# A change to a kernel

A Trainium2 kernel in Tile. Each change is traced through the code before it is run; then its result is given, and at the end why.

## The inputs

From the reference program:

~~~python
D_MODEL = 1024
BATCH = 1
SEQ = 1024
DEPTH = 1
HEAD_DIM = 64
D_A = D_MODEL // 4
D_B = 3 * D_MODEL // 8
D_C = 3 * D_MODEL // 8
D_MIX = D_A + D_B + D_C
N_HEADS_A = D_A // HEAD_DIM
N_BLOCKS_B = D_B // HEAD_DIM
N_HEADS_C = D_C // HEAD_DIM
CHUNK = 128
CONV_B = 4
LRU_C = 8.0
LORA_W = 64
LORA_A = 64
LORA_G = 128
D_FF = 2816
CONV_FF = 3
N_MOD = 6
EPS = 1e-6
LN_EPS = 1e-5
GN_EPS = 64e-5
P_A = 2 * D_A
P_B = 2 * D_B
P_C = 3 * D_C + LORA_W + LORA_A + LORA_G
P_IN = P_A + P_B + P_C
_first_inputs = first_inputs
_narrow_inputs = first_inputs
CHUNK_2 = 64
D_MIX_2 = D_MODEL
S5_WIDTH = D_MIX_2 // 2
S5_GROUP = 16
S5_GROUPS = S5_WIDTH // S5_GROUP
S5_STATE = 64
S5_DT_MIN = 0.001
S5_DT_MAX = 0.1
RET_WIDTH = D_MIX_2 - S5_WIDTH
RET_HEADS = 4
RET_DV = RET_WIDTH // RET_HEADS
RET_DK = RET_DV // 2
D_IN = S5_WIDTH + 2 * RET_HEADS * RET_DK + 2 * RET_WIDTH
CONV_W = 3
ROPE_BASE = 10000.0
DEEPNORM_ALPHA = (2.0 * DEPTH) ** 0.25
DEEPNORM_BETA = (8.0 * DEPTH) ** -0.25
def setup_inputs(seed=0):
    out = dict(first_inputs(seed))
    for name, value in second_inputs(seed + 1).items():
        if name != "x":
            out[name + "_2"] = value
    return out
def setup_inputs(seed=0):
    import zlib
    import numpy as np
    out = dict(_drawn_inputs(seed))
    spreads = {}
    factors = {'rwkv_k_k': 2.694, 's5_lambda_re_2': 3.237, 's5_glu_b_2': 8.0, 's5_out_gain_2': 4.303}
    for name, (base, spread) in spreads.items():
        noise = np.random.default_rng([zlib.crc32(name.encode()), seed]).standard_normal(out[name].shape)
        drawn = base * np.exp(spread * noise) if base else spread * noise
        out[name] = __import__('jax').numpy.asarray(drawn.astype(out[name].dtype))
    for name, factor in factors.items():
        out[name] = (out[name] * factor).astype(out[name].dtype)
    return out
~~~

## The kernel

This version passes the check below. Parts that the changes do not touch are left out, as marked.

~~~python
import math
from contextlib import ExitStack
import numpy as np
import concourse.bass as bass
from concourse import mybir
F32 = mybir.dt.float32
F32R = mybir.dt.float32r
AF = mybir.ActivationFunctionType
ALU = mybir.AluOpType
PSUM = bass.MemoryType.PSUM
DRAM = bass.MemoryType.DRAM
P = 128
D = 1024
S = 1024
T = 512
KT = 8
FF = 22
GROUPS = [4, 4, 4, 4, 4, 2]
EPS = 1e-6
LN_EPS = 1e-5
GN_EPS = 64e-5
DECAY = -math.exp(-0.5)
ALPHA = 2.0 ** 0.25
_PAR = [
# ... lines 25 to 29 left out
    ("s5_d_2", 4), ("s5_glu_b_2", 4), ("s5_out_gain_2", 4), ("ret_gn_gain_2", 4),
    ("ln1_g_2", 8), ("ln1_b_2", 8), ("ffn_conv_w_2", 66), ("ffn_conv_b_2", 22),
    ("ln2_g_2", 8), ("ln2_b_2", 8),
]
PAR = {}
# ... lines 35 to 38 left out
NPAR = _o
def _constants():
# ... lines 41 to 44 left out
    def put(name, a):
        off[name] = (sum(c.shape[1] for c in cols), a.shape[1])
        cols.append(np.ascontiguousarray(a.astype(f)))
    put("ident", np.eye(P))
    head = (i[:, None] // 64) == (i[None, :] // 64)
    put("ones", np.ones((P, P)))
    put("hones", head * 1.0)
    put("center", np.eye(P) - head / 64.0)
# ... lines 53 to 66 left out
    put("causal", (i[:, None] <= i[None, :]) * 1.0)
    sm = np.ones((P, 64))
    sm[:, 0] = 0.0
    put("scanm", sm)
# ... lines 71 to 73 left out
def _retention():
    f = np.float64
    g = np.log1p(-(2.0 ** (-5.0 - np.arange(4, dtype=f))))
    s, t = np.arange(P)[:, None, None], np.arange(P)[None, None, :]
    keep = (s // 64) <= (t // 64)
    mask = np.where(keep, np.exp(np.abs(t - s) * g[None, :, None]), 0.0) / 8
    gh = np.repeat(g, 32)
    xi = np.exp((np.arange(P)[None, :] + 1.0) * gh[:, None])
    zeta = np.exp((127.0 - np.arange(P))[:, None] * gh[None, :]) / 8
    return np.concatenate([mask.reshape(P, 512), xi, zeta, np.exp(128.0 * gh)[:, None]], 1).astype(np.float32)
def _rope():
    f = np.float32
    fr = np.power(f(10000.0), -np.arange(32, dtype=f) / f(32)).astype(f)
    a = (np.arange(S, dtype=f)[None, :] * np.tile(fr, 4)[:, None]).astype(f)
    return np.stack([np.cos(a), np.sin(a)]).astype(f)
RETC = _retention()
ROPE = _rope()
CONST, COFF = _constants()
def _fm(v):
    return np.ascontiguousarray(np.asarray(v).reshape(-1, P).T)
def _wtiles(w, order):
    k = w.shape[0] // P
    t = w.reshape(k, P, w.shape[1] // P, P).transpose(2, 1, 0, 3)
    return np.ascontiguousarray(t[order]).reshape(len(order), P, k * P)
def _down(w):
    out = []
    a = 0
    for gs in GROUPS:
        fw = 1024 // gs
        blk = w[a * P:(a + gs) * P].reshape(gs, P, D // fw, fw).transpose(2, 1, 0, 3)
        out.append(blk.reshape(D // fw, P, 1024))
        a += gs
    return np.ascontiguousarray(np.concatenate(out, 0))
WIN_C = [19, 20, 13, 14, 15, 10, 16, 11, 17, 12, 18]
WIN_U = [0, 1]
WIN_B = [4, 5, 6, 7, 8, 9]
def layout(inp):
    g = {k: np.asarray(v) for k, v in inp.items()}
    A = {}
# ... lines 113 to 121 left out
    A["w_mod"] = np.ascontiguousarray(g["w_mod"][0])
    w = g["w_in"][0]
    A["w_in"] = _wtiles(w, WIN_C + WIN_U + WIN_B)
    A["w_inv"] = np.ascontiguousarray(
        w[:, 256:512].reshape(2, 4, P, 256).transpose(0, 2, 1, 3)).reshape(2, P, 1024)
# ... lines 127 to 166 left out
class K:
    def __init__(self, tc, A, ctx, dbg=None):
        self.tc, self.nc, self.A, self.ctx = tc, tc.nc, A, ctx
        self.dbgs = dbg or {}
        pool = lambda name, bufs=1, **k: ctx.enter_context(tc.tile_pool(name=name, bufs=bufs, **k))
        self.cst = pool("cst")
        self.xp = pool("xp", 10)
        self.ap = pool("ap", 32)
        self.wp = pool("wp", 3)
        self.gp = pool("gp", 5)
        self.mp = pool("mp", 8)
        self.dp = pool("dp", space=DRAM)
# ... lines 179 to 181 left out
        self.par_t = self.cst.tile([P, NPAR], F32, name="par")
        self.con_t = self.cst.tile([P, CONST.shape[1]], F32, name="con")
# ... lines 184 to 186 left out
    def par(self, name, j=0, n=1):
        o, k = PAR[name]
        return self.par_t[:, o + j:o + j + n]
    def con(self, name):
        o, k = COFF[name]
        return self.con_t[:, o:o + k]
    def small(self, n, name):
        return self.cst.tile([P, n], F32, name=name, tag=name)
    def m2(self, name="m2", w=512, dt=F32):
        return self.mp.tile([P, 520], dt, name=name, tag="m2")[:, 0:w]
    def m4(self, name="m4"):
        return self.mp.tile([P, 1024], F32, name=name, tag="m4", bufs=6)
    def mt(self, w, name, bufs=2):
        return self.mp.tile([P, w], F32, name=name, tag=name, bufs=bufs)
    def x4(self, n, w=512):
        return self.mp.tile([P, 520], F32, name=f"x4{n}", tag=f"x4{n}", bufs=1)[:, 0:w]
    def ps(self, name="px"):
        return self.px.tile([P, 512], F32, name=name, tag="px")
    def pmm(self, name="pm"):
        return self.pm.tile([P, 512], F32, name=name, tag="pm")
    def dram(self, shape, name):
        return self.dp.tile(shape, F32, name=name, tag=name)
    def dbg(self, name, ap):
        if name in self.dbgs:
            self.nc.sync.dma_start(self.dbgs[name], ap)
    def unit(self, src):
        nc = self.nc
        raw = self.wp.tile([P, 1024], F32, name="wr", tag="wr", bufs=2)
        nc.sync.dma_start(raw, src)
        h = self.wp.tile([P, 1024], F32R, name="wh", tag="wh")
        l = self.wp.tile([P, 1024], F32R, name="wl", tag="wl")
        nc.scalar.copy(h, raw)
        nc.vector.tensor_sub(l, raw, h.bitcast(F32))
        return h, l
    def split(self, src):
        nc = self.nc
        h = self.ap.tile([P, T], F32R, name="ah", tag="a")
        l = self.ap.tile([P, T], F32R, name="al", tag="a")
        nc.scalar.copy(h, src)
        nc.vector.tensor_sub(l, src, h.bitcast(F32))
        return h, l
    def mm3(self, ps, w, x, start, stop):
        mm = self.nc.tensor.matmul
        mm(ps, w[1], x[0], start=start, stop=False)
        mm(ps, w[0], x[1], start=False, stop=False)
        mm(ps, w[0], x[0], start=False, stop=stop)
    def gemm(self, u, xs, ps=None):
        ps = self.pmm() if ps is None else ps
        n = len(xs)
        for k, x in enumerate(xs):
            sl = slice(k * P, k * P + P)
            self.mm3(ps, (u[0][:, sl], u[1][:, sl]), x, k == 0, k == n - 1)
        return ps
    def rstd(self, sq, eps, n=1024.0):
        nc = self.nc
        ps = self.ps("st")
        for b in range(4):
            nc.tensor.matmul(ps[:, b:b + 1], sq[:, b * P:b * P + P], self.con("ones")[:, 0:1], start=True, stop=True)
        r = self.mt(4, "rs")
        nc.vector.tensor_scalar(r, ps[:, 0:4], 1.0 / n, eps, op0=ALU.mult, op1=ALU.add)
        nc.scalar.sqrt(r, r)
        nc.vector.reciprocal(r, r)
        dg = self.gp.tile([P, T], F32, name="dg", tag="cv")
        for b in range(4):
            nc.vector.tensor_scalar(dg[:, b * P:b * P + P], self.con("ident"), r[:, b:b + 1], None, op0=ALU.mult)
        pb = self.ps("rb")
        nc.tensor.matmul(pb, self.con("ones"), dg, start=True, stop=True)
        rb = self.gp.tile([P, T], F32, name="rb", tag="rb", bufs=1)
        nc.scalar.copy(rb, pb)
        return rb
    def sumsq(self, tiles):
        nc = self.nc
        acc = self.gp.tile([P, T], F32, name="sq", tag="sq", bufs=1)
        for k, x in enumerate(tiles):
            if k == 0:
                nc.scalar.square(acc, x)
            else:
                t = self.gp.tile([P, T], F32, name="sqt", tag="cv")
                nc.scalar.square(t, x)
                nc.vector.tensor_add(acc, acc, t)
        return acc
    def norm_mod(self, tiles, G, SH):
        nc = self.nc
        rb = self.rstd(self.sumsq(tiles), EPS)
        out = []
        for k, x in enumerate(tiles):
            t = self.gp.tile([P, T], F32, name="nt", tag="cv")
            nc.vector.scalar_tensor_tensor(t, x, G[:, k:k + 1], rb, op0=ALU.mult, op1=ALU.mult)
            h = self.ap.tile([P, T], F32R, name="ah", tag="a")
            l = self.ap.tile([P, T], F32R, name="al", tag="a")
            nc.scalar.activation(h, t, AF.Identity, bias=SH[:, k:k + 1])
            nc.vector.scalar_tensor_tensor(l, t, SH[:, k:k + 1], h.bitcast(F32), op0=ALU.add, op1=ALU.subtract)
            out.append((h, l))
        return out
    def mod_init(self):
        nc = self.nc
        self.cact = self.small(8, "cact")
        nc.scalar.activation(self.cact, self.par("c", 0, 8), AF.Silu)
        self.mod = self.small(48, "mod")
    def mod_chunk(self, m, eng):
        nc = self.nc
        acc = self.m4("macc")
        for k in range(KT):
            raw = self.wp.tile([P, 1024], F32, name="wm", tag="wr", bufs=2)
            nc.sync.dma_start(raw, self.A["w_mod"][k * P:k * P + P, m * 1024:(m + 1) * 1024])
            c = self.cact[:, k:k + 1]
            if k == 0:
                nc.vector.tensor_scalar(acc, raw, c, None, op0=ALU.mult)
            else:
                nc.vector.scalar_tensor_tensor(acc, raw, c, acc, op0=ALU.mult, op1=ALU.add)
            yield
        ps = self.ps("mod")
        for f in range(8):
            nc.tensor.matmul(ps[:, f:f + 1], acc[:, f * P:f * P + P], self.con("ones")[:, 0:1], start=True, stop=True)
        nc.vector.tensor_add(self.mod[:, m * 8:m * 8 + 8], ps[:, 0:8], self.par("b_mod", m * 8, 8))
        yield
    def gain(self, norm, sc, name):
        g = self.small(8, name)
        self.nc.vector.scalar_tensor_tensor(g, self.mod[:, sc * 8:sc * 8 + 8], 1.0, self.par(norm, 0, 8), op0=ALU.add, op1=ALU.mult)
        return g
    def consts1(self):
        nc, A = self.nc, self.A
        ld = lambda name, w: (lambda t: (nc.sync.dma_start(t, A[name]), t)[1])(self.cst.tile([P, w], F32, name=name, tag=name))
        self.sguw = ld("sgu_w", 512)
        self.sgub = ld("sgu_b", 256)
        self.gates = ld("gates", 768)
        self.lora = ld("lora", 768)
        w4 = self.sguw.rearrange("p (h t) -> p h t", h=4)
        nc.vector.tensor_mul(w4, w4, self.con("causal").unsqueeze(1).to_broadcast((P, 4, P)))
        for q in range(2):
            ps = self.ps("rsw")
            for h in range(2):
                nc.tensor.matmul(ps[64 * h:64 * h + 64, 0:P], self.con("ones")[:, 0:64], w4[:, 2 * q + h, :], start=True, stop=True)
            nc.vector.scalar_tensor_tensor(self.sgub[:, q * P:q * P + P], ps[:, 0:P], self.par("sgu_ln_b", q),
                                           self.sgub[:, q * P:q * P + P], op0=ALU.mult, op1=ALU.add)
        self.mu1 = self.small(11, "mu1")
        nc.vector.tensor_scalar(self.mu1, self.par("rwkv_mu", 0, 11), -1.0, 1.0, op0=ALU.mult, op1=ALU.add)
        self.ka1 = self.small(3, "ka1")
        nc.vector.tensor_scalar(self.ka1, self.par("rwkv_k_a", 0, 3), -1.0, 1.0, op0=ALU.mult, op1=ALU.add)
        lam = self.par("lru_lambda", 0, 3)
        a = self.small(3, "spa")
        nc.scalar.activation(a, lam, AF.Abs)
        nc.scalar.activation(a, a, AF.Exp, scale=-1.0)
        nc.scalar.activation(a, a, AF.Ln, bias=1.0)
        b = self.small(3, "spb")
        nc.vector.tensor_scalar(b, lam, -1.0, 0.0, op0=ALU.mult, op1=ALU.max)
        self.sp8 = self.small(3, "sp8")
        nc.vector.tensor_add(a, a, b)
        nc.vector.tensor_scalar(self.sp8, a, 8.0, None, op0=ALU.mult)
        self.sp8n = self.small(3, "sp8n")
        nc.vector.tensor_scalar(self.sp8n, a, -8.0, None, op0=ALU.mult)
        self.tail_c = self.small(11, "tail_c")
        self.tail_x = self.small(9, "tail_x")
        self.h_lru = self.small(3, "h_lru")
        self.state = [self.small(64, f"st{j}") for j in range(3)]
        for j in range(3):
            nc.vector.memset(self.state[j], 0.0)
        self.ttf = [self.small(512, f"ttf{n}") for n in range(2)]
        for n in range(2):
            nc.gpsimd.memset(self.ttf[n], 0.0)
        self.tails = {}
    def conv(self, ps, taps, bias, tail, half, out):
        nc = self.nc
        n = len(taps)
        nc.scalar.activation(out, ps, AF.Identity, bias=bias, scale=taps[0])
        for d in range(1, n):
            nc.vector.scalar_tensor_tensor(out[:, d:], ps[:, :T - d], taps[d], out[:, d:], op0=ALU.mult, op1=ALU.add)
            if half:
                nc.vector.scalar_tensor_tensor(out[:, 0:d], tail[:, n - 1 - d:n - 1], taps[d], out[:, 0:d], op0=ALU.mult, op1=ALU.add)
        if not half:
            nc.scalar.copy(tail, ps[:, T - n + 1:T])
    def w_in(self, half, hs):
        nc, A = self.nc, self.A
        pd = self.dram([22, P, T], f"p{half}")
        self.pd = getattr(self, "pd", {})
        self.pd[half] = pd
        for i, tl in enumerate(WIN_C):
            ps = self.gemm(self.unit(A["w_in"][i]), hs)
            o = self.gp.tile([P, T], F32, name="pc", tag="cv")
            j = tl - 10
            nc.scalar.activation(o, ps, AF.Copy, scale=self.mu1[:, j:j + 1])
            mu = self.par("rwkv_mu", j)
            nc.vector.scalar_tensor_tensor(o[:, 1:], ps[:, :T - 1], mu, o[:, 1:], op0=ALU.mult, op1=ALU.add)
            if half:
                nc.vector.scalar_tensor_tensor(o[:, 0:1], self.tail_c[:, j:j + 1], mu, o[:, 0:1], op0=ALU.mult, op1=ALU.add)
            else:
                nc.scalar.copy(self.tail_c[:, j:j + 1], ps[:, T - 1:T])
            nc.sync.dma_start(pd[j], o)
            yield
        uv = [self.unit(A["w_inv"][n]) for n in range(2)]
        for b2 in range(2):
            ps = self.pmm()
            for b in range(2):
                sl = slice((2 * b2 + b) * P, (2 * b2 + b + 1) * P)
                for k in range(KT):
                    u, kk = uv[k // 4], k % 4
                    x = (hs[k][0][:, sl], hs[k][1][:, sl])
                    w = (u[0][:, kk * 256:kk * 256 + 256], u[1][:, kk * 256:kk * 256 + 256])
                    o = ps[:, b * 256:b * 256 + 256]
                    nc.tensor.matmul(o, x[1], w[0], start=k == 0, stop=False)
                    nc.tensor.matmul(o, x[0], w[1], start=False, stop=False)
                    nc.tensor.matmul(o, x[0], w[0], start=False, stop=k == KT - 1)
            v = self.gp.tile([P, T], F32, name="pv", tag="cv")
            nc.scalar.activation(v, ps, AF.Gelu_apprx_tanh)
            nc.sync.dma_start(pd[13 + b2], v)
            yield
        for n in range(2):
            ps = self.gemm(self.unit(A["w_in"][11 + n]), hs)
            u = self.gp.tile([P, T], F32, name="pu", tag="cv")
            nc.scalar.activation(u, ps, AF.Gelu_apprx_tanh)
            nc.sync.dma_start(pd[11 + n], u)
            yield
        for n in range(6):
            ps = self.gemm(self.unit(A["w_in"][13 + n]), hs)
            o = self.gp.tile([P, T], F32, name="pb", tag="cv")
            if n < 3:
                taps = [self.par("lru_conv_w", 3 * (3 - d) + n) for d in range(4)]
                self.conv(ps, taps, self.par("lru_conv_b", n), self.tail_x[:, 3 * n:3 * n + 3], half, o)
            else:
                nc.scalar.activation(o, ps, AF.Gelu_apprx_tanh)
            nc.sync.dma_start(pd[15 + n], o)
            yield
    def take(self, half, j, name="pt"):
        t = self.m2(name)
        self.nc.sync.dma_start(t, self.pd[half][j])
        return t
    def sgu(self, half, put):
        nc = self.nc
        w4 = self.sguw.rearrange("p (h t) -> p h t", h=4)
        vs = []
        for b2 in range(2):
            v = self.take(half, 13 + b2, "sv")
            vv = v.rearrange("p (b d) -> p b d", b=2)
            for b in range(2):
                st = self.mt(6, "bst")
                mv = self.mt(2, "bmv")
                nc.vector.bn_stats(st, vv[:, b])
                nc.vector.bn_aggr(mv, st)
                rr = self.mt(1, "brs")
                nc.vector.tensor_scalar(rr, mv[:, 1:2], LN_EPS, None, op0=ALU.add)
                nc.scalar.sqrt(rr, rr)
                nc.vector.reciprocal(rr, rr)
                nc.vector.tensor_scalar(vv[:, b], vv[:, b], mv[:, 0:1], rr, op0=ALU.subtract, op1=ALU.mult)
            vs.append(vv)
            yield
        for q in range(2):
            u = self.take(half, 11 + q, "su")
            ps = self.ps("sg")
            for n in range(4):
                for h in range(2):
                    hd = 2 * q + h
                    nc.tensor.matmul(ps[64 * h:64 * h + 64, n * P:n * P + P], vs[n // 2][:, n % 2, hd * 64:hd * 64 + 64],
                                     w4[:, hd, :], start=True, stop=True)
            t = self.m2("st")
            t3, p3 = (a.rearrange("p (n t) -> p n t", n=4) for a in (t, ps))
            nc.vector.scalar_tensor_tensor(t3, p3, self.par("sgu_ln_g", q),
                                           self.sgub[:, q * P:q * P + P].unsqueeze(1).to_broadcast((P, 4, P)),
                                           op0=ALU.mult, op1=ALU.add)
            nc.vector.tensor_mul(t, t, u)
            put(q, t)
            yield
    def lru(self, half, put):
        nc = self.nc
        for j in range(3):
            xr = self.take(half, 15 + j, "xr")
            g = []
            for n, bn in enumerate(("lru_b_a", "lru_b_x")):
                ps = self.ps("lg")
                nc.tensor.matmul(ps, self.gates[:, (3 * n + j) * P:(3 * n + j + 1) * P], xr, start=True, stop=True)
                t = self.m2("lgt")
                nc.scalar.activation(t, ps, AF.Sigmoid, bias=self.par(bn, j))
                g.append(t)
            r, i = g
            nc.vector.tensor_mul(i, i, xr)
            a = xr
            nc.scalar.activation(a, r, AF.Exp, scale=self.sp8n[:, j:j + 1])
            nc.scalar.activation(r, r, AF.Tanh, scale=self.sp8[:, j:j + 1])
            a2 = self.m2("a2")
            nc.scalar.square(a2, a)
            nc.vector.scalar_tensor_tensor(r, a2, 1.0, r, op0=ALU.add, op1=ALU.mult)
            nc.scalar.sqrt(r, r)
            nc.vector.tensor_mul(i, i, r)
            h = a2
            nc.vector.tensor_tensor_scan(h, a, i, self.h_lru[:, j:j + 1] if half else 0.0, op0=ALU.mult, op1=ALU.add)
            if not half:
                nc.vector.tensor_copy(self.h_lru[:, j:j + 1], h[:, T - 1:T])
            yg = self.take(half, 18 + j, "yg")
            nc.vector.tensor_mul(h, h, yg)
            put(2 + j, h)
            yield
    def rwkv(self, half, put):
        nc = self.nc
        mm = nc.tensor.matmul
        CH = 8
# ... lines 481 to 488 left out
        for j in range(3):
# ... lines 490 to 524 left out
            AR, BK = self.m4("AR"), self.m4("BK")
# ... lines 526 to 530 left out
            E = cm.rearrange("p (c e t) -> p c e t", c=4, e=2)
# ... lines 532 to 550 left out
            BT, UV, RX = self.m4("BT"), self.m4("UV"), self.m4("RX")
# ... lines 552 to 573 left out
            M = []
# ... lines 575 to 598 left out
            def nt(h, c, q):
                s, b = (0, q) if q < 2 else (1, q - 2)
                o = (64 if s == 0 else 0) + 32 * b
                return M[h][32 * q:32 * q + 32, c, s, o:o + 32]
            blocks = [(h, c) for h in range(2) for c in range(4)]
            TT = self.m2("TT")
# ... lines 605 to 613 left out
            X = self.mt(256, "X", 2)
# ... lines 615 to 627 left out
            for lv in range(1, 5):
# ... lines 629 to 634 left out
                X = self.mt(256, "X", 2)
# ... lines 636 to 648 left out
            F = self.ttf[j % 2]
# ... lines 650 to 656 left out
            for u, (h, c) in enumerate(blocks):
                for s in range(2):
                    q = 2 * s
                    o = 32 if s else 96
                    mm(pn[32 * q + 32:32 * q + 64, 0, u], M[h][32 * q:32 * q + 32, c, s, o:o + 32], TTv[32 * q:32 * q + 32, u, 0],
                       start=True, stop=True, tile_position=(32 * q, 32 * q + 32))
            X = self.mt(256, "X", 2)
# ... lines 664 to 675 left out
            W = self.m2("W")
# ... lines 677 to 689 left out
            MR = self.m4("MR")
            MR5 = MR.rearrange("p (c s n k) -> p c s n k", c=4, s=2, n=2)
            for s in range(2):
# ... lines 693 to 695 left out
                for c in range(4):
                    for h in range(2):
                        hs_ = slice(64 * h, 64 * h + 64)
                        mm(p4[hs_, c, 0], W3[rs, 4 * h + c], BT4[rs, c, s, 64 * h:64 * h + 64], start=True, stop=True)
                        mm(p4[hs_, c, 1], W3[rs, 4 * h + c], M[h][rs, c, s, 64 * s:64 * s + 64], start=True, stop=True)
                nc.vector.tensor_sub(MR5[:, :, s, 0], self.con("id64").unsqueeze(1).to_broadcast((P, 4, 64)), p4[:, :, 0])
                nc.vector.tensor_sub(MR5[:, :, s, 1], A4[:, :, 3 * s], p4[:, :, 1])
            yield
            SC = self.m2("SC")
            S3 = SC.rearrange("p (c v) -> p c v", c=CH)
            nc.vector.tensor_scalar(S3[:, 0], self.state[j], ef[:, CH:CH + 1], None, op0=ALU.mult)
            for ch in range(CH):
                c, s = ch // 2, 1 - ch % 2
                ps = self.ps("sc")
                for h in range(2):
# ... lines 711 to 713 left out
                    mm(ps[hs_, 0:64], MR5[hs_, c, s, 0], S3[hs_, ch], start=False, stop=True)
                dst = S3[:, ch + 1] if ch < CH - 1 else self.state[j]
                nc.vector.tensor_scalar(dst, ps[:, 0:64], ef[:, ch:ch + 1], None, op0=ALU.mult)
            yield
# ... lines 718 to 729 left out
            pv = self.ps("gn")
            mm(pv, self.con("hones"), t, start=True, stop=True)
            nc.vector.tensor_scalar(t, pv, 1.0 / 64, GN_EPS, op0=ALU.mult, op1=ALU.add)
            nc.scalar.sqrt(t, t)
# ... lines 734 to 742 left out
    def scan_mask(self):
        if not hasattr(self, "scm"):
            self.scm = self.small(512, "scm")
            self.nc.gpsimd.tensor_copy(self.scm.rearrange("p (c t) -> p c t", c=8),
                                       self.con("scanm").unsqueeze(1).to_broadcast((P, 8, 64)))
        return self.scm
    def mix1(self, half):
        yd = self.dram([8, P, T], f"y{half}")
        self.yd = getattr(self, "yd", {})
        self.yd[half] = yd
        def put(k, t):
            self.nc.sync.dma_start(yd[k], t)
        yield from self.sgu(half, put)
        yield from self.lru(half, put)
        yield from self.rwkv(half, put)
    def acts(self, src):
        out = []
        for k in range(KT):
            t = self.gp.tile([P, T], F32, name="ya", tag="cv")
            self.nc.sync.dma_start(t, src[k])
            out.append(self.split(t))
        return out
    def w_out1(self, half, ys, xs):
        nc = self.nc
        for f in range(8):
            ps = self.gemm(self.unit(self.A["w_out"][f]), ys)
            x = self.xp.tile([P, T], F32, name="x", tag="x")
            nc.sync.dma_start(x, self.A["xT"][f, :, half * T:half * T + T])
            nc.vector.scalar_tensor_tensor(x, ps, self.mod[:, 16 + f:17 + f], x, op0=ALU.mult, op1=ALU.add)
            xs.append(x)
            yield
    def ffn(self, blk, half, hs, acc):
        nc, A = self.nc, self.A
        sfx = "" if blk == 1 else "_2"
        up, down = A[f"up{blk}"], A[f"down{blk}"]
        tails = self.tails.setdefault(blk, self.small(44, f"ft{blk}"))
        first = 0
        un = 0
        pend = None
        def down_group(grp):
            nonlocal un
            n0, gs, gt = grp
            per = 8 // gs
            for uu in range(gs):
                u = self.unit(down[un])
                un += 1
                for q in range(per):
                    f = uu * per + q
                    ps = self.pmm()
                    for k in range(gs):
                        o = k * per * P + q * P
                        self.mm3(ps, (u[0][:, o:o + P], u[1][:, o:o + P]), gt[k], k == 0, k == gs - 1)
                    if blk == 1:
                        nc.vector.scalar_tensor_tensor(acc[f], ps, self.mod[:, 40 + f:41 + f], acc[f], op0=ALU.mult, op1=ALU.add)
                    elif n0 == 0:
                        nc.vector.scalar_tensor_tensor(acc[f], acc[f], ALPHA, ps, op0=ALU.mult, op1=ALU.add)
                    else:
                        nc.vector.tensor_add(acc[f], acc[f], ps)
                yield
        for gs in GROUPS:
            cvs = []
            for i in range(gs):
                n = first + i
                ps = self.gemm(self.unit(up[n]), hs)
                cv = self.gp.tile([P, T], F32, name="cv", tag="cv")
                taps = [self.par("ffn_conv_w" + sfx, 22 * (2 - d) + n) for d in range(3)]
                self.conv(ps, taps, self.par("ffn_conv_b" + sfx, n), tails[:, 2 * n:2 * n + 2], half, cv)
                nc.scalar.activation(cv, cv, AF.Silu)
                cvs.append(cv)
                yield
            gt = []
            for i in range(gs):
                n = first + i
                ps = self.gemm(self.unit(up[22 + n]), hs)
                nc.vector.tensor_mul(cvs[i], cvs[i], ps)
                gt.append(self.split(cvs[i]))
                yield
            if pend is not None:
                yield from down_group(pend)
            pend = (first, gs, gt)
            first += gs
        yield from down_group(pend)
    def s5_prep(self):
        nc, A = self.nc, self.A
        mul, add, sub = nc.vector.tensor_mul, nc.vector.tensor_add, nc.vector.tensor_sub
        NG = 32
        self.Ed, self.Gd, self.Fd = (self.dram([4, P, 1024], n) for n in ("s5E", "s5G", "s5F"))
        self.tab = self.dram([4, 3, P, 520], "s5t")
        sgn = self.con("sign")
        q = {}
        def sm(name):
            q[name] = self.cst.tile([P, NG], F32, name="s5" + name, tag="s5" + name)
            return q[name]
# ... lines 836 to 861 left out
        wr, wi, dn = sm("wr"), sm("wi"), sm("dn")
# ... lines 863 to 878 left out
        PR, PI = (pw[:, 288 * n:288 * n + 288].rearrange("p (g k) -> p g k", k=9) for n in range(2))
        rv = self.m2("s5rv")
        QR, QI = (rv[:, 256 * n:256 * n + 256].rearrange("p (g k) -> p g k", k=8) for n in range(2))
# ... lines 882 to 915 left out
        s5d = self.cst.tile([P, 8], F32, name="s5d", tag="s5d")
# ... lines 917 to 926 left out
        for b in range(4):
            gs = slice(8 * b, 8 * b + 8)
            E = self.m4("s5E")
# ... lines 930 to 946 left out
            for k0 in (1, 0):
                F = self.m4("s5F")
# ... lines 949 to 971 left out
        for _ in range(3):
# ... lines 973 to 977 left out
        for b in range(4):
# ... lines 979 to 1002 left out
            yield
    def consts2(self):
        nc = self.nc
        self.s5x = self.small(32, "s5x")
        nc.gpsimd.memset(self.s5x, 0.0)
        self.retR = self.small(256, "retR")
        nc.gpsimd.memset(self.retR, 0.0)
    def w_in2(self, half, hs):
        nc, A = self.nc, self.A
        pd = self.dram([12, P, T], f"q{half}")
        ud = self.dram([2, P, 1024], f"u{half}")
        self.qd = getattr(self, "qd", {})
        self.ud = getattr(self, "ud", {})
        self.qd[half], self.ud[half] = pd, ud
        def tokens(cols):
            pss = [self.pmm() for _ in range(4)]
            for un in range(4):
                u = self.unit(A["w_in2t"][un])
                for b in range(4):
                    for kk in range(2):
                        k = 2 * un + kk
                        x = [cols(t, b) for t in hs[k]]
                        w = [t[:, kk * 512:kk * 512 + 512] for t in u]
                        nc.tensor.matmul(pss[b], x[1], w[0], start=k == 0, stop=False)
                        nc.tensor.matmul(pss[b], x[0], w[1], start=False, stop=False)
                        nc.tensor.matmul(pss[b], x[0], w[0], start=False, stop=k == KT - 1)
                yield pss
        uts = [self.m4("ut") for _ in range(2)]
        for f in range(4):
            ps = self.gemm(self.unit(A["w_in2"][8 + f]), hs)
            o = self.gp.tile([P, T], F32, name="pu", tag="cv")
            for b in range(2):
                nc.scalar.copy(o[:, b * 256:b * 256 + 256].rearrange("p (l h n) -> p l h n", l=2, h=4),
                               ps[:, b * 256:b * 256 + 256].rearrange("p (n h l) -> p l h n", n=32, h=4))
            pt = self.ps("ut")
            for i in range(4):
                nc.tensor.transpose(pt[:, i * P:i * P + P], o[:, i * P:i * P + P], self.con("ident"))
            for b in range(2):
                nc.scalar.copy(uts[b].rearrange("p (g l c) -> p l g c", g=32, l=2)[:, :, 8 * f:8 * f + 8],
                               pt[:, b * 256:b * 256 + 256].rearrange("p (l g c) -> p l g c", l=2, g=8))
            yield
        for b in range(2):
            u8 = self.m4("u8")
            nc.vector.transpose(u8, uts[b])
            nc.sync.dma_start(ud[b], u8)
        yield
        for n in range(4):
            ps = self.gemm(self.unit(A["w_in2"][n]), hs)
            o = self.gp.tile([P, T], F32, name="pq", tag="cv")
            nc.scalar.copy(o, ps)
            nc.sync.dma_start(pd[n], o)
            yield
        for pss in tokens(lambda t, i: t[:, i * P:i * P + P]):
            yield
        for b in range(4):
            o = self.gp.tile([P, T], F32, name="pv", tag="cv")
            nc.scalar.copy(o, pss[b])
            nc.sync.dma_start(pd[4 + b], o)
        for n in range(4):
            ps = self.gemm(self.unit(A["w_in2"][4 + n]), hs)
            o = self.gp.tile([P, T], F32, name="pg", tag="cv")
            nc.scalar.activation(o, ps, AF.Silu)
            nc.sync.dma_start(pd[8 + n], o)
            yield
    def s5(self, half, put):
        nc = self.nc
        mul, add, sub = nc.vector.tensor_mul, nc.vector.tensor_add, nc.vector.tensor_sub
        ys = []
        for b in range(4):
            E, G, F = self.m4("E"), self.m4("G"), self.m4("F")
# ... lines 1073 to 1134 left out
        for f2 in range(2):
            u = self.unit(self.A["glu"][f2])
            for f in range(2):
# ... lines 1138 to 1142 left out
                z = self.gp.tile([P, T], F32, name="glz", tag="cv")
                nc.scalar.activation(z, ps, AF.Sigmoid, bias=self.par("s5_glu_b_2", n))
                mul(ys[n], ys[n], z)
            yield
        rb = self.rstd(self.sumsq(ys), LN_EPS, 512.0)
        for n in range(4):
            nc.vector.scalar_tensor_tensor(ys[n], ys[n], self.par("s5_out_gain_2", n), rb, op0=ALU.mult, op1=ALU.mult)
            put(n, ys[n])
        yield
    def ret(self, half, put):
        nc = self.nc
        mul, add, sub = nc.vector.tensor_mul, nc.vector.tensor_add, nc.vector.tensor_sub
        mm = nc.tensor.matmul
        pd = self.qd[half]
        ld = lambda src, name: (lambda t: (nc.sync.dma_start(t, src), t)[1])(self.m2(name))
        cos, sin = (ld(self.A["rope"][n, :, half * T:half * T + T], f"rope{n}") for n in range(2))
        rc = self.m4("retc")[:, 0:769]
        nc.sync.dma_start(rc, self.A["ret"])
        mask = rc[:, 0:512].rearrange("p (h t) -> p h t", h=4)
# ... lines 1162 to 1165 left out
        for n in range(2):
            a1, a2 = ld(pd[2 * n], "r1"), ld(pd[2 * n + 1], "r2")
            t = self.m4("rt")
            mul(t[:, 0:512], a2, sin)
            mul(t[:, 512:1024], a1, sin)
# ... lines 1171 to 1176 left out
        q, k = qk
        qx = self.m4("qx")
        for n in range(2):
            mul(v4(qx[:, n * 512:n * 512 + 512]), v4(q[n]), b4(xi))
        kt = self.m4("kt")
        for n in range(2):
            ps = self.ps("rk")
            for b in range(4):
                nc.tensor.transpose(ps[:, b * P:b * P + P], k[n][:, b * P:b * P + P], self.con("ident"))
            mul(v4(kt[:, n * 512:n * 512 + 512]), v4(ps), b4(zeta))
        yield
        vs = []
        for c2 in range(2):
            v = self.m4("rv")
            nc.sync.dma_start(v.rearrange("p (b x) -> p b x", b=2), pd[4 + 2 * c2:6 + 2 * c2].rearrange("b p x -> p b x"))
            v3 = v.rearrange("p (h e) -> p h e", h=8)
# ... lines 1193 to 1196 left out
        RS = self.m4("RS").rearrange("p (b n e) -> p b n e", b=4, n=2)
        carry = self.retR.rearrange("p (n e) -> p n e", n=2)
        nc.gpsimd.tensor_copy(RS[:, 0], carry)
        for b in range(4):
            ps = self.ps("rr")[:, 0:256].rearrange("p (n e) -> p n e", n=2)
            for h in range(4):
                hs = slice(32 * h, 32 * h + 32)
                for n in range(2):
                    mm(ps[hs, n], kt[:, n * 512 + b * P + 32 * h:n * 512 + b * P + 32 * h + 32], vs[b][:, h * P:h * P + P], start=True, stop=True)
            dst = RS[:, b + 1] if b < 3 else carry
            nc.vector.scalar_tensor_tensor(dst, RS[:, b], g128, ps, op0=ALU.mult, op1=ALU.add)
        yield
        for h in range(4):
# ... lines 1210 to 1225 left out
            pv = self.ps("rv")
            mm(pv, self.con("ones"), t, start=True, stop=True)
            nc.vector.tensor_scalar(t, pv, 1.0 / P, LN_EPS, op0=ALU.mult, op1=ALU.add)
            nc.scalar.sqrt(t, t)
# ... lines 1230 to 1234 left out
            yield
    def mix2(self, half):
        yd = self.dram([8, P, T], f"z{half}")
        self.zd = getattr(self, "zd", {})
        self.zd[half] = yd
        def put(k, t):
            self.nc.sync.dma_start(yd[k], t)
        yield from self.s5(half, put)
        yield from self.ret(half, put)
    def norm_final(self, half, xs):
        nc = self.nc
        xd = self.dram([8, P, T], f"xn{half}")
        self.xn = getattr(self, "xn", {})
        self.xn[half] = xd
        rb = self.rstd(self.sumsq(xs), EPS)
        out = []
        for k, x in enumerate(xs):
            t = self.gp.tile([P, T], F32, name="nt", tag="cv")
            nc.vector.scalar_tensor_tensor(t, x, self.par("norm_final", k), rb, op0=ALU.mult, op1=ALU.mult)
            nc.sync.dma_start(xd[k], t)
            out.append(self.split(t))
        return out
    def w_out2(self, half, ys, xs):
        nc = self.nc
        for f in range(8):
            ps = self.gemm(self.unit(self.A["w_out2"][f]), ys)
            x = self.xp.tile([P, T], F32, name="x", tag="x")
            nc.sync.dma_start(x, self.xn[half][f])
            nc.vector.scalar_tensor_tensor(x, x, ALPHA, ps, op0=ALU.mult, op1=ALU.add)
            xs.append(x)
            yield
    def layer_norm(self, xs, g, b):
        nc = self.nc
        acc = self.gp.tile([P, T], F32, name="sm", tag="sq", bufs=1)
        nc.vector.tensor_add(acc, xs[0], xs[1])
        for x in xs[2:]:
            nc.vector.tensor_add(acc, acc, x)
        ps = self.ps("mu")
        nc.tensor.matmul(ps, self.con("ones"), acc, start=True, stop=True)
        for x in xs:
            nc.vector.scalar_tensor_tensor(x, ps, -1.0 / 1024, x, op0=ALU.mult, op1=ALU.add)
        rb = self.rstd(self.sumsq(xs), LN_EPS)
        for k, x in enumerate(xs):
            nc.vector.scalar_tensor_tensor(x, x, self.par(g, k), rb, op0=ALU.mult, op1=ALU.mult)
            nc.scalar.activation(x, x, AF.Identity, bias=self.par(b, k))
def weave(main, fill, ratio):
    acc = 0.0
    for _ in main:
        acc += ratio
        while fill is not None and acc >= 1.0:
            acc -= 1.0
            if next(fill, "end") == "end":
                fill = None
    if fill is not None:
        for _ in fill:
            pass
def run(g):
    for _ in g:
        pass
def body(tc, A, out, dbg=None, upto=99):
    with ExitStack() as ctx:
        k = K(tc, A, ctx, dbg)
        nc = tc.nc
        k.mod_init()
        k.consts1()
        k.consts2()
        xload = lambda half: [(lambda t: (nc.sync.dma_start(t, A["xT"][f, :, half * T:half * T + T]), t)[1])(
            k.xp.tile([P, T], F32, name="x0", tag="x")) for f in range(8)]
        for m in (1, 0):
            run(k.mod_chunk(m, None))
        G1 = k.gain("norm_mix", 1, "G1")
        h = k.norm_mod(xload(0), G1, k.mod[:, 0:8])
        prep = k.s5_prep()
        weave(k.w_in(0, h), prep, 1.0)
        h = k.norm_mod(xload(1), G1, k.mod[:, 0:8])
        weave(k.w_in(1, h), k.mix1(0), 1.5)
        for m in (2, 4, 3, 5):
            run(k.mod_chunk(m, None))
        k.dbg("mod", k.mod)
        xa, xb = [], []
        run(k.w_out1(0, k.acts(k.yd[0]), xa))
        G2 = k.gain("norm_ffn", 4, "G2")
        h = k.norm_mod(xa, G2, k.mod[:, 24:32])
        weave(k.ffn(1, 0, h, xa), k.mix1(1), 0.6)
        run(k.w_out1(1, k.acts(k.yd[1]), xb))
        for n in range(8):
            k.dbg(f"x2_{n}", xa[n])
        h2a = k.norm_final(0, xa)
        h = k.norm_mod(xb, G2, k.mod[:, 24:32])
        run(k.w_in2(0, h2a))
        weave(k.ffn(1, 1, h, xb), k.mix2(0), 0.3)
        ya = []
        run(k.w_out2(0, k.acts(k.zd[0]), ya))
        for n in range(8):
            k.dbg(f"z0_{n}", k.zd[0][n])
        h2b = k.norm_final(1, xb)
        k.layer_norm(ya, "ln1_g_2", "ln1_b_2")
        for n in range(8):
            k.dbg(f"x3_{n}", ya[n])
        run(k.w_in2(1, h2b))
        h = [k.split(x) for x in ya]
        weave(k.ffn(2, 0, h, ya), k.mix2(1), 0.3)
        yb = []
        run(k.w_out2(1, k.acts(k.zd[1]), yb))
        k.layer_norm(ya, "ln2_g_2", "ln2_b_2")
        for n in range(8):
            nc.sync.dma_start(out[n * P:n * P + P, 0:T], ya[n])
        k.layer_norm(yb, "ln1_g_2", "ln1_b_2")
        h = [k.split(x) for x in yb]
        run(k.ffn(2, 1, h, yb))
        k.layer_norm(yb, "ln2_g_2", "ln2_b_2")
        for n in range(8):
            nc.sync.dma_start(out[n * P:n * P + P, T:2 * T], yb[n])
def kernel(**inputs):
    import concourse.bacc as _bacc
    import concourse.tile as _tile
    from concourse import mybir as _mybir
    from concourse.bass_utils import run_bass_kernel_spmd as _run
    nc = _bacc.Bacc("TRN2", target_bir_lowering=False, num_devices=1)
    arrays, A = {}, {}
    for name, a in layout(inputs).items():
        arrays[f"in_{name}_dram"] = a
        A[name] = nc.dram_tensor(f"in_{name}_dram", a.shape, _mybir.dt.from_np(a.dtype), kind="ExternalInput").ap()
    out = nc.dram_tensor("out_0_dram", (D, S), _mybir.dt.float32, kind="ExternalOutput").ap()
    with _tile.TileContext(nc) as tc:
        body(tc, A, out)
    r = _run(nc, [arrays], core_ids=[0])
    return np.ascontiguousarray(r.results[0]["out_0_dram"].T)[None]
~~~

## The check

Each version is built for the chip and then run in the instruction-level simulator with its race detector on. The run must end, and the outputs must be finite and agree with the reference within bounds. A version can fail by a data race, a semaphore race, a deadlock, NaN or inf, wrong values, a read of memory that it has not written, or a refusal by the build. The simulator fills memory that was never written with NaN and refuses most reads of bytes that still belong to an earlier tile. Tile gives a tile its slot at its first write; tiles of one tag take their slots in the order in which the code first writes them, while other ready work may be reordered; a deadlock over slots is found when the kernel is built. The race detector takes semaphore waits and drains, with what follows from them, as order. Queue order serves between TensorE's matmuls and transposes, except in the row-tile case below; on another engine it does not order a compute instruction's write after an earlier compute instruction's read, whatever the distance. It also counts as data races, when nothing orders them, two engines on one PSUM bank and 32-partition quadrant, reads included; two matmuls from different row tiles of one tiling mode into one bank and quadrant; and two Pool instructions in which different Q7 cores both read or both write the same 16 partitions, the cores being counted from each operand's start partition. A wait on an engine's compute instruction covers its earlier compute instructions. Most reads of SBUF or PSUM bytes last written under another tensor's name are refused, padding included.

## Change 1, to the kernel above

~~~diff
--- before.py
+++ after.py
@@ -1,5 +1,6 @@
 import math
 from contextlib import ExitStack
+from itertools import chain
 import numpy as np
 import concourse.bass as bass
 from concourse import mybir
@@ -265,9 +266,9 @@
                 nc.scalar.square(t, x)
                 nc.vector.tensor_add(acc, acc, t)
         return acc
-    def norm_mod(self, tiles, G, SH):
-        nc = self.nc
-        rb = self.rstd(self.sumsq(tiles), EPS)
+    def norm_mod(self, tiles, G, SH, rb=None):
+        nc = self.nc
+        rb = self.rstd(self.sumsq(tiles), EPS) if rb is None else rb
         out = []
         for k, x in enumerate(tiles):
             t = self.gp.tile([P, T], F32, name="nt", tag="cv")
@@ -285,19 +286,22 @@
         self.mod = self.small(48, "mod")
     def mod_chunk(self, m, eng):
         nc = self.nc
-        acc = self.m4("macc")
+        acc = [self.gp.tile([P, T], F32, name="macc", tag="cv") for _ in range(2)]
         for k in range(KT):
             raw = self.wp.tile([P, 1024], F32, name="wm", tag="wr", bufs=2)
             nc.sync.dma_start(raw, self.A["w_mod"][k * P:k * P + P, m * 1024:(m + 1) * 1024])
             c = self.cact[:, k:k + 1]
-            if k == 0:
-                nc.vector.tensor_scalar(acc, raw, c, None, op0=ALU.mult)
-            else:
-                nc.vector.scalar_tensor_tensor(acc, raw, c, acc, op0=ALU.mult, op1=ALU.add)
-            yield
-        ps = self.ps("mod")
+            for n in range(2):
+                r = raw[:, n * T:n * T + T]
+                if k == 0:
+                    nc.vector.tensor_scalar(acc[n], r, c, None, op0=ALU.mult)
+                else:
+                    nc.vector.scalar_tensor_tensor(acc[n], r, c, acc[n], op0=ALU.mult, op1=ALU.add)
+            yield
+        ps = self.pmm("mod")
         for f in range(8):
-            nc.tensor.matmul(ps[:, f:f + 1], acc[:, f * P:f * P + P], self.con("ones")[:, 0:1], start=True, stop=True)
+            o = (f % 4) * P
+            nc.tensor.matmul(ps[:, f:f + 1], acc[f // 4][:, o:o + P], self.con("ones")[:, 0:1], start=True, stop=True)
         nc.vector.tensor_add(self.mod[:, m * 8:m * 8 + 8], ps[:, 0:8], self.par("b_mod", m * 8, 8))
         yield
     def gain(self, norm, sc, name):
@@ -752,9 +756,9 @@
         self.yd[half] = yd
         def put(k, t):
             self.nc.sync.dma_start(yd[k], t)
+        yield from self.rwkv(half, put)
         yield from self.sgu(half, put)
         yield from self.lru(half, put)
-        yield from self.rwkv(half, put)
     def acts(self, src):
         out = []
         for k in range(KT):
@@ -1258,7 +1262,11 @@
         nc = self.nc
         for f in range(8):
             ps = self.gemm(self.unit(self.A["w_out2"][f]), ys)
-            x = self.xp.tile([P, T], F32, name="x", tag="x")
+            if half:
+                two = self.m4("x2") if f % 2 == 0 else two
+                x = two[:, (f % 2) * T:(f % 2) * T + T]
+            else:
+                x = self.xp.tile([P, T], F32, name="x", tag="x")
             nc.sync.dma_start(x, self.xn[half][f])
             nc.vector.scalar_tensor_tensor(x, x, ALPHA, ps, op0=ALU.mult, op1=ALU.add)
             xs.append(x)
@@ -1277,17 +1285,17 @@
         for k, x in enumerate(xs):
             nc.vector.scalar_tensor_tensor(x, x, self.par(g, k), rb, op0=ALU.mult, op1=ALU.mult)
             nc.scalar.activation(x, x, AF.Identity, bias=self.par(b, k))
-def weave(main, fill, ratio):
+def weave(main, fill, ratio, steps=None):
     acc = 0.0
-    for _ in main:
+    n = 0
+    while steps is None or n < steps:
+        if next(main, "end") == "end":
+            return
+        n += 1
         acc += ratio
-        while fill is not None and acc >= 1.0:
+        while acc >= 1.0:
             acc -= 1.0
-            if next(fill, "end") == "end":
-                fill = None
-    if fill is not None:
-        for _ in fill:
-            pass
+            next(fill, "end")
 def run(g):
     for _ in g:
         pass
@@ -1295,34 +1303,43 @@
     with ExitStack() as ctx:
         k = K(tc, A, ctx, dbg)
         nc = tc.nc
-        k.mod_init()
-        k.consts1()
-        k.consts2()
         xload = lambda half: [(lambda t: (nc.sync.dma_start(t, A["xT"][f, :, half * T:half * T + T]), t)[1])(
             k.xp.tile([P, T], F32, name="x0", tag="x")) for f in range(8)]
+        x0 = xload(0)
+        k.mod_init()
+        rb = k.rstd(k.sumsq(x0), EPS)
         for m in (1, 0):
             run(k.mod_chunk(m, None))
         G1 = k.gain("norm_mix", 1, "G1")
-        h = k.norm_mod(xload(0), G1, k.mod[:, 0:8])
-        prep = k.s5_prep()
-        weave(k.w_in(0, h), prep, 1.0)
-        h = k.norm_mod(xload(1), G1, k.mod[:, 0:8])
-        weave(k.w_in(1, h), k.mix1(0), 1.5)
-        for m in (2, 4, 3, 5):
-            run(k.mod_chunk(m, None))
+        h0 = k.norm_mod(x0, G1, k.mod[:, 0:8], rb)
+        k.consts1()
+        k.consts2()
+        wa = k.w_in(0, h0)
+        mods = chain(*(k.mod_chunk(m, None) for m in (2, 4, 3, 5)))
+        weave(wa, mods, 1.0, 11)
+        h1 = k.norm_mod(xload(1), G1, k.mod[:, 0:8])
+        fill = k.mix1(0)
+        main = chain(wa, k.w_in(1, h1))
+        for _ in range(32):
+            weave(main, fill, R1, 1)
+            next(mods, None)
+        run(fill)
+        run(mods)
         k.dbg("mod", k.mod)
         xa, xb = [], []
         run(k.w_out1(0, k.acts(k.yd[0]), xa))
         G2 = k.gain("norm_ffn", 4, "G2")
         h = k.norm_mod(xa, G2, k.mod[:, 24:32])
-        weave(k.ffn(1, 0, h, xa), k.mix1(1), 0.6)
-        run(k.w_out1(1, k.acts(k.yd[1]), xb))
+        fill = chain(k.mix1(1), k.s5_prep())
+        weave(k.ffn(1, 0, h, xa), fill, 0.9)
+        weave(k.w_out1(1, k.acts(k.yd[1]), xb), fill, 0.9)
         for n in range(8):
             k.dbg(f"x2_{n}", xa[n])
         h2a = k.norm_final(0, xa)
         h = k.norm_mod(xb, G2, k.mod[:, 24:32])
         run(k.w_in2(0, h2a))
-        weave(k.ffn(1, 1, h, xb), k.mix2(0), 0.3)
+        run(fill)
+        weave(k.ffn(1, 1, h, xb), k.mix2(0), 0.32)
         ya = []
         run(k.w_out2(0, k.acts(k.zd[0]), ya))
         for n in range(8):
@@ -1333,18 +1350,23 @@
             k.dbg(f"x3_{n}", ya[n])
         run(k.w_in2(1, h2b))
         h = [k.split(x) for x in ya]
-        weave(k.ffn(2, 0, h, ya), k.mix2(1), 0.3)
+        main = k.ffn(2, 0, h, ya)
+        weave(main, k.mix2(1), 0.36, 66 - 10)
         yb = []
         run(k.w_out2(1, k.acts(k.zd[1]), yb))
+        k.layer_norm(yb, "ln1_g_2", "ln1_b_2")
+        run(main)
+        h = [k.split(x) for x in yb]
+        main = k.ffn(2, 1, h, yb)
+        weave(main, iter(()), 0, 8)
         k.layer_norm(ya, "ln2_g_2", "ln2_b_2")
         for n in range(8):
             nc.sync.dma_start(out[n * P:n * P + P, 0:T], ya[n])
-        k.layer_norm(yb, "ln1_g_2", "ln1_b_2")
-        h = [k.split(x) for x in yb]
-        run(k.ffn(2, 1, h, yb))
+        run(main)
         k.layer_norm(yb, "ln2_g_2", "ln2_b_2")
         for n in range(8):
             nc.sync.dma_start(out[n * P:n * P + P, T:2 * T], yb[n])
+R1 = 1.6
 def kernel(**inputs):
     import concourse.bacc as _bacc
     import concourse.tile as _tile
~~~

### Trace

1. Hunks, in order.
 - Import: adds `chain`.
 - `norm_mod`: optional `rb`, a tile of tag `rb` (bufs=1).
 - `mod_chunk`: accumulator moves from one `m4` tile to two [128,512] tiles of tag `cv` (5 slots); its PSUM tile moves from tag `px` to `pm`.
 - `mix1`: `rwkv` before `sgu` and `lru`.
 - `w_out2`: for half 1, `x` is half of an `m4` tile (tag `m4`, 6 slots) in place of tag `x` (10 slots).
 - `weave`: step limit; `fill` is no longer drained at the end.
 - `body`: input load and `rstd` first; mods woven into `w_in`; `s5_prep` chained behind `mix1(1)`; `ffn(2,0)` stopped at step 56 with `w_out2(1)` placed before its rest; `ffn(2,1)` split at step 8. Tags `a`, `wr`, `wh`, `wl`, `pm`, `cv` are involved.
 - `R1 = 1.6` at module level.

2. `norm_mod` and the head of `body`. `rb = k.rstd(k.sumsq(x0), EPS)` writes the only slot of tag `rb`; the next user of that tag is `norm_mod(xload(1))`, after `norm_mod(x0, ..., rb)` has read it. Between them only `mod_chunk` and `consts1`/`consts2` run, and none takes `rb`. `cact` and `mod` are made in `mod_init` before the chunks. `tail_c`, `tail_x` and `tails` are made in `consts1`, before any `w_in` step runs. `x0` takes 8 of 10 slots of `x`; `xload(1)` needs 6 of them released, and `norm_mod(x0)` is the last reader, earlier in code. This closes.

3. `mod_chunk`. `acc[n]` is written first at k=0 by `tensor_scalar` and accumulated for k=1..7 over columns 0–511 and 512–1023. For f=5, `acc[1]` at o=128 is original column 640, which is 5*128. Two `cv` slots stay held across yields; a `w_in` step needs one, `sumsq` and `norm_mod` one at a time, so 5 suffice. The PSUM tile gets 8 one-column groups, each complete in one matmul with start and stop, so cleared bits of neighbours lose no partial sum (the Trainium skill's PSUM page: `first_mm` clears bits, not data). Values agree.

4. `mods` completeness: four chunks of 9 yields are 36. `weave(wa, mods, 1.0, 11)` makes 11 nexts, the loop of 32 makes up to 32, and `run(mods)` drains. G2 reads `mod` afterwards. Fine.

5. Does `mix1(0)` read `pd[0]` before it is written? The first 11 steps of `w_in(0)` write j=0..10, all that `WIN_C` holds. Then each call `weave(main, fill, R1, 1)` restarts `acc` at 0.0, so 1.6 gives one fill step per main step, not 1.6. `wa` has 10 steps left: pd 13,14 at trips 1–2, 11,12 at 3–4, 15..20 at 5–10. `rwkv` has at least two printed yields per j, so at least 6; `sgu` begins no earlier than trip 7 and `lru` at trip 11, when `pd[20]` is written. The main chain holds 10+21=31 steps, so the 32nd call just meets its end. `run(fill)` drains. This closes even on the smallest count.

6. Tag `a` at that point: `h0` holds 16 tiles and is still needed by the rest of `wa`, `h1` takes 16 more: 32 of `pool("ap", 32)`. Exactly full. The printed parts of `rwkv`, `sgu` and `lru` take none from `a`.

7. Later undrained fills. `ffn` has 22+22+22=66 steps. At 0.9 that gives 59 steps of `mix1(1)` before `acts(yd[1])`; the yields inside `rwkv` are partly left out. `s5_prep` is drained by `run(fill)` before `mix2(0)`. `mix2(0)` gets 21 steps (66*0.32=21.12) and `mix2(1)` 20 (56*0.36=20.16); its yields are partly left out in `s5` and `ret`, so completeness cannot be counted.

8. The stop at `66 - 10`. Steps of `ffn(2,0)`: group 0 takes 8 (4 cv, 4 gt, no pend); groups 1 to 4 take 12 each, so group 4 ends at 8+48=56, after `down_group` of group 3. Left: group 5 with 2 cv and 2 gt, 4 steps of down for group 4, 2 for group 5, which is 10. The generator is therefore suspended with what still live in tag `a`?
 - `h = [k.split(x) for x in ya]`: 8 pairs, 16 tiles, still to be read by `self.gemm(self.unit(up[n]), hs)` for n=20,21 and `up[22 + n]`.
 - `gt` of group 4: 4 pairs, 8 tiles, to be read by its `down_group`.
 That is 24 live tiles whose last readers lie inside the later `run(main)`.

9. Next in code is `run(k.w_out2(1, k.acts(k.zd[1]), yb))`. `acts` calls `self.split(t)` for 8 k: 16 new tiles of tag `a`. 24+16=40 against 32 slots. Slots 25–32 serve k=0..3; the `ah` of k=4 finds none. Can an earlier tile of the 16 be released? No: `ys[0]` is read by every one of the 8 gemms in `w_out2`, up to f=7, and the gemm for f=0 already needs `ys[4]`.

10. Can the later `run(main)` run ahead and release the 24? Its first act is `self.unit(up[20])`, which writes tiles of tags `wr` (2 slots), `wh` and `wl` (3 slots each). Tiles of one tag are first written in code order, and `w_out2`'s eight units precede it. Unit f=0 holds its `wh` and `wl` until gemm f=0 ends; f=1 and f=2 take the other two slots; f=3 has none. So `up[20]` stays behind f=3..7, which wait for gemm f=0. Gemm f=0 waits for `ys[4]`; `ys[4]` waits for a slot of `a`; that slot waits for `up`/`down` gemms; those wait for `wh`. The cycle is closed, on every schedule, because tag order is fixed.

11. Could hidden parts free anything? The pool sizes `pool("ap", 32)` and `pool("wp", 3)` are printed, and `split` and `unit` give no other bufs for `a`, `wh` and `wl`. Any further holder of `a` in `mix2` would only make it tighter. In the original, `ffn(2,0)` ended before `acts(k.zd[1])`, so 16 tiles faced 32 free slots.

12. Remaining places. `x2` takes 4 `m4` tiles of 6, and no later code in `body` asks for `m4`. `x` slices of [128,512] are plain SBUF operands for the DMA and VectorE. `layer_norm(yb)` before `run(main)` uses `cv`, `sq`, `rb` and PSUM only. In `ffn(2,1)`, `h` takes 16 of `a` after `run(main)`, and the 8-step pause holds 16+8 with no further split in between. `weave(main, iter(()), 0, 8)` just steps 8 times.

13. Forecast: the certain fault is the slot cycle over `a` and `wh`/`wl` at `w_out2(1)`, met while the kernel is built. A possible unfinished `mix2` would show only in a run, after that. The build is expected to report a deadlock.

Verdict before the run: it deadlocks (chance of passing: 4 in 100).

### Result

The version deadlocked.

~~~text
DeadlockException: Deadlock detected!
Tile ah_18576 (needed by I-18578, InstTensorCopy from kernel.py::226) is waiting for a slot of tag 'a' of pool 'ap' (bufs=32); all of that tag's slots are held by ah_15875, ah_15879, ah_15883, ah_15887, ah_15891, ah_15895, ah_15899, ah_15903, ah_18230, ah_18266, ah_18338, ah_18374, ah_18552, ah_18558, ah_18564, ah_18570, al_15876, al_15880, al_15884, al_15888, al_15892, al_15896, al_15900, al_15904, al_18231, al_18267, al_18339, al_18375, al_18553, al_18559, al_18565, al_18571.
Tile wh_18701 (needed by I-18703, InstTensorCopy from kernel.py::219) is waiting for a slot of tag 'wh' (without tag= or offset=, a tile's tag is its name) of pool 'wp' (bufs=3); all of that tag's slots are held by wh_18600, wh_18634, wh_18667.
Tile wr_18766 (needed by I-18767, InstDMACopy from kernel.py::216) is waiting for a slot of tag 'wr' (without tag= or offset=, a tile's tag is its name) of pool 'wp' (bufs=2); all of that tag's slots are held by wr_18699, wr_18732.
If the tiles on a line above must be live at the same time, raise bufs= for their tag or give some of them another tag.
  line 1381, in kernel: with _tile.TileContext(nc) as tc:
~~~

## Trying a fix

Steps 8 to 10 found it. ah_18576 is the `ah` of k=4 in `acts`; ah_15875 to ah_15903 are `h`, ah_18230 to ah_18374 group 4's `gt`, and ah_18552 to ah_18570 k=0..3, each with its `al`: 32. wh_18701 and wr_18766 wait behind full tags too.

~~~diff
--- before.py
+++ after.py
@@ -1352,5 +1352,5 @@
         h = [k.split(x) for x in ya]
         main = k.ffn(2, 0, h, ya)
-        weave(main, k.mix2(1), 0.36, 66 - 10)
+        weave(main, k.mix2(1), 0.36, 66 - 6)
         yb = []
         run(k.w_out2(1, k.acts(k.zd[1]), yb))
~~~

Step 60 ends the last gate gemms, so `h` can be released. Groups 4 and 5 then hold 8+4=12 tiles of tag `a`; `acts` adds 16, giving 28 of 32. No `cv` tile stays held, and the six remaining steps are only `down_group`. `mix2(1)` gets 21 steps instead of 20, but it is still not drained, and some of its yields are left out: unwritten `zd[1]` is the main remaining risk, with races in parts not yet run. Chance of passing: 84 in 100.

The patched version passed the check.

The run confirms the slot count, and that 21 fill steps complete `mix2(1)`, a risk the forecast rested on left-out yields; it was not on a chip. The patch cures the fault for the check. It gives up part of an overlap: six steps of `ffn(2, 0)` stay behind `w_out2(1)`, not ten. `pool("ap", 32)` raised to 40 is another place; whether memory suffices was not tested.

## Why change 1 failed

Tile first writes the tiles of one tag in code order, as the check's description says, and a slot passes on once its holder's last use is over. A generator suspended before those uses keeps its slots until its rest runs. Here the rest could not run ahead: its first weight tiles, of tags `wh` and `wl`, come after those of `w_out2(1)` in code order, and those slots were held by units whose gemms waited for `ys[4]`. The inserted work had to hold 16 tiles of tag `a` at once and found 8 free slots, so neither side could go on. Before the change, `weave` ran `ffn(2, 0)` to its end ahead of `acts(k.zd[1])`.

On a chip. The build stops while the instructions are being ordered, so no program exists and nothing reaches a chip.

The trace in hindsight. The forecast was right. Steps 8 to 10 decided it. Two side claims are false.

Step 2: "Between them only `mod_chunk` and `consts1`/`consts2` run". The first 11 steps of `w_in(0)` and `gain` run there too; neither takes `rb`.

Step 12: `layer_norm(yb)` "uses `cv`, `sq`, `rb` and PSUM only". `rstd` also takes tag `rs` through `self.mt(4, "rs")`.

Step 7 is loose in "59 steps of `mix1(1)`": they are steps of `fill`, which chains `s5_prep` behind `mix1(1)`, so for `mix1(1)` alone 59 is an upper limit.

Step 7 left the completeness of `mix2` open because of left-out lines. The patched version passed with 21 fill steps for `mix2(0)` and int(60*0.36)=21 for `mix2(1)`, so both suffice. The 20 steps that the failing version gave `mix2(1)` were never run.

To carry over. When a change suspends a generator and puts other work before its rest, count the tiles whose last readers lie after the pause, add those the inserted work must hold together, and compare the sum with the tag's `bufs`. Then check whether the rest could run ahead, or is held behind the inserted work by the code order of another tag.
